# Hybrid attention and recurrent layer followed by a block-routed sixteen-expert MoE

A Trainium2 kernel in raw Bass, and a series of changes to it. Each change is traced through the code, then its result is given.

The kernel runs one layer on raw engine streams that counted semaphores alone order: split-precision projections, attention and a linear recurrence first, then routing, then an expert loop over `nblk` blocks of 32 rows, with `nblk` between 16 and 47. In that loop Pool gathers a block's rows into `xring`, PE transposes them and multiplies by the weights that SP refills in three slots, and the scalar and vector engines move results between PSUM and `xs`, `hsil`, `hT` and four `ysb` buffers. The scalar queue stores each `ysb` to `y_d` in DRAM with four DMAs that count on `y_st[q]`; the scalar and vector loops run in steps of four, so up to three steps lie past `nblk` and are fed by `pe.sem_inc(S[done], 3)`. Pool then waits for the whole of every `y_st[q]` and gathers each token's two expert rows, the first accumulated into `x1`, the second placed in `fin[t][2]`. `residual`, `moments` and `normalise` form the last layer norm, and SP stores `out`.

## The inputs

The reference program's inputs, by name, type and shape:

~~~text
x: float32 [1, 512, 1024]
c: float32 [1, 1024]
ada_w: float32 [1, 1024, 6144]
ada_b: float32 [1, 6144]
w_in: float32 [1, 1024, 5376]
attn_sink: float32 [1, 16]
rel_bias: float32 [32, 16]
conv_w: float32 [1, 4, 1024]
conv_b: float32 [1, 1024]
lru_wa: float32 [1, 8, 128, 128]
lru_ba: float32 [1, 1024]
lru_wx: float32 [1, 8, 128, 128]
lru_bx: float32 [1, 1024]
lru_lambda: float32 [1, 1024]
w_out: float32 [1, 1024, 1024]
ln1_g: float32 [1, 1024]
ln1_b: float32 [1, 1024]
router_w: float32 [1024, 16]
router_b: float32 [16]
moe_w_gate: float32 [1, 16, 1024, 512]
moe_w_up: float32 [1, 16, 1024, 512]
moe_w_down: float32 [1, 16, 512, 1024]
ln2_g: float32 [1, 1024]
ln2_b: float32 [1, 1024]
~~~

## The kernel

This version passes the check below. Parts that the changes do not touch are left out, as marked.

~~~python
import math
from contextlib import ExitStack
import numpy as np
import concourse.bass as bass
from concourse import mybir
ALU = mybir.AluOpType
ACT = mybir.ActivationFunctionType
AX = mybir.AxisListType
F32 = mybir.dt.float32
F32R = mybir.dt.float32r
I32 = mybir.dt.int32
U32 = mybir.dt.uint32
P = 128
D = 1024
KT = D // P
T = 512
NT = T // P
NQ, HD = 16, 64
WIN = 128
NBUCKET, MAXDIST = 32, 128
NE, GRP, EPG = 16, 4, 4
FF = 512
FT = FF // P
ALPHA = 2 ** 0.25
EPS = 1e-5
LRU_C = 8.0
MASKED = -1e30
COL_Q, COL_K, COL_V, COL_LX = 0, 1024, 1152, 1280
COL_LG, COL_GA, COL_GB = 2304, 3328, 4352
TILES = ([("k", 0, COL_K), ("v", 0, COL_V)]
# ... lines 31 to 35 left out
NPROJ = len(TILES)
AT = {(kind, i): s for s, (kind, i, _) in enumerate(TILES)}
NSLOT = NPROJ + 1
SPLITS = ([[s + 2] for s in range(39)] + [[41, 42], [43, 44], [45, 46], [47, 48], [49]])
NU = 16
START = [13 + (3 * n) // 2 for n in range(NU)]
UNIT_AT = {s: n for n, s in enumerate(START)}
# ... lines 43 to 45 left out
SUB = 32
NOVER = 31
NBLK = NE + NOVER
TCOL = NBLK + 5
NSLOTS = 3
C_ID, C_LOW, C_HOT, C_TOK, C_EXP, C_LT, C_GT, C_COLG, C_SEL, C_END = 0, 128, 256, 640, 644, 660, 676, 692, 693, 709
C_IOTA, C_ROW, C_FLIP = C_END, C_END + 64, C_END + 64 + P
FIRST, MORE, LAST, NUM = 0, NE, 2 * NE, 3 * NE
# ... lines 54 to 80 left out
def hybrid_layer(nc, x, c, ada_w, ada_b, w_in, attn_sink, rel_bias, conv_w, conv_b, lru_wa, lru_ba,
                 lru_wx, lru_bx, lru_lambda, w_out, ln1_g, ln1_b, router_w, router_b, moe_w_gate,
                 moe_w_up, moe_w_down, ln2_g, ln2_b, consts, out):
    def dram(name, shape, dt=F32):
        return nc.dram_tensor(name, shape, dt, kind="Internal").ap()
# ... lines 86 to 90 left out
    with ctx:
        base = 16512
        top = [base]
        def region(nbytes):
            at = top[0]
            top[0] += nbytes
            assert top[0] <= 229344, top[0]
            return at
        def at(offset, name, shape, dt=F32):
            size = 4 * int(np.prod(shape[1:]))
            assert offset + size <= 229344, name
            return nc.alloc_sbuf_tensor_at(name, shape, dt, offset=offset), offset + size
        KB = 1024
        R_S = region(5 * KB + 768)
        R_A = region(16 * KB)
        R_B = region(16 * KB)
        R_W = region(36 * KB)
        R_Q = region(16 * KB)
        R_U = region(32 * KB)
        R_Y = region(16 * KB)
        R_Z = region(32 * KB)
        R_T = region(38 * KB)
        def small(name, shape, dt=F32):
            t, end = at(small.at, name, shape, dt)
            small.at = (end + 31) // 32 * 32
            assert small.at <= R_A
            return t
# ... lines 118 to 214 left out
        def route(name, shape, dt=F32):
            t, route.at = at(route.at, name, shape, dt)
            route.at = (route.at + 31) // 32 * 32
            return t
# ... lines 219 to 283 left out
        psum = ctx.enter_context(nc.psum_tensor("psum", [P, 8, 512], F32))
# ... lines 285 to 287 left out
        XB = (1, 2, 3, 5)
        def sem(name):
            return ctx.enter_context(nc.semaphore(name))
# ... lines 291 to 316 left out
        S = {n: sem(n) for n in names}
# ... lines 318 to 325 left out
        def load_gate_up(sp, e, slot, half):
            ks = slice(4 * half, 4 * half + 4)
            for m, v in enumerate((wg_v, wu_v)):
                sp.dma_start(wgu[slot][m][:, ks, :], v[e][:, ks, :]).then_inc(gu_in[slot][half], 16)
        def load_down(sp, e, slot):
            for half in range(2):
                sp.dma_start(wdn[slot][:, 2 * half:2 * half + 2, :], wd_v[e][:, half, :, :]).then_inc(dn_in[slot], 16)
        @block.sync
        def _(sp):
# ... lines 335 to 339 left out
            def load_tile(t):
                if t >= 3:
                    sp.wait_ge(S["split_lo"], t - 2)
                if t < NPROJ:
                    col = TILES[t][2]
                    sp.dma_start(raw[t % 3][:, :].rearrange("p (k n) -> p k n", k=KT),
                                 w_in_v[:, :, col:col + P]).then_inc(raw_in[t % 3], 16)
                else:
                    k = t - NPROJ
                    sp.dma_start(raw[t % 3][:, :], w_out[0, k * P:(k + 1) * P, :]).then_inc(raw_in[t % 3], 16)
# ... lines 350 to 354 left out
            def load_bias(hg):
                if hg >= 2:
                    sp.wait_ge(S["logit_done"], 4 * (hg - 1))
                for par in range(2):
                    src = bass.AP(bias_vec_d.tensor, (4 * hg + par) * 384, [[1, P], [2 * 384, 2], [1, 256]])
                    sp.dma_start(bias[hg % 2][:, par, :, :], src).then_inc(bias_in[hg % 2], 16)
# ... lines 361 to 381 left out
            def row_of(i):
                return mod_flat[i * D:(i + 1) * D].partition_broadcast(P)
            sp.wait_ge(S["proj_ps"], NPROJ - 2)
            sp.dma_start(gate1r[:, :], row_of(0)).then_inc(rows_in, 16)
            sp.wait_ge(S["proj_ps"], NPROJ)
            for t in range(NT):
                sp.dma_start(x1[:, t, :], x[0, t * P:(t + 1) * P, :]).then_inc(x1_in, 16)
                if t == 0:
                    sp.dma_start(a2r[:, :], row_of(3)).then_inc(rows_in, 16)
                    sp.dma_start(b2r[:, :], row_of(1)).then_inc(rows_in, 16)
            sp.wait_ge(S["y_lo"], KT)
            load_gate_up(sp, 0, 0, 0)
# ... lines 394 to 397 left out
            for g in range(4):
                sp.dma_start(gate2c[32 * g:32 * g + 32, :],
                             mod_flat[2 * D + 256 * g:2 * D + 256 * g + 256].partition_broadcast(32)).then_inc(ln1_in, 16)
            load_gate_up(sp, 1, 1, 0)
            load_gate_up(sp, 1, 1, 1)
# ... lines 403 to 406 left out
            sp.wait_ge(S["logits_ps"], NT)
            sp.dma_start(g1r[:, :], ln1_g[0].partition_broadcast(P)).then_inc(ln1_in, 16)
            sp.dma_start(b1r[:, :], ln1_b[0].partition_broadcast(P)).then_inc(ln1_in, 16)
            load_gate_up(sp, 2, 2, 0)
            load_gate_up(sp, 2, 2, 1)
            load_down(sp, 2, 2)
            sp.wait_ge(S["ctrl_done"], 1)
            sp.wait_ge(S["wcol_ps"], 1)
            sp.dma_start(g2r[:, :], ln2_g[0].partition_broadcast(P)).then_inc(rows_in, 16)
            sp.dma_start(be2r[:, :], ln2_b[0].partition_broadcast(P)).then_inc(rows_in, 16)
            def refill(e, slot, last):
                sp.wait_ge(S["gu_ps"], last + 1)
                load_gate_up(sp, e, slot, 0)
                load_gate_up(sp, e, slot, 1)
                sp.wait_ge(S["d_ps"], last + 1)
                load_down(sp, e, slot)
            with sp.Fori(1, 5) as trip:
                for slot in range(NSLOTS):
                    last = sp.value_load(ctrl[0:1, bass.ds(3 * trip + (LAST + slot - 3), 1)], min_val=0, max_val=NBLK - 1)
                    refill(3 * trip + slot, slot, last)
            last = sp.value_load(ctrl[0:1, LAST + 12:LAST + 13], min_val=0, max_val=NBLK - 1)
            refill(15, 0, last)
            for t in range(NT):
                sp.wait_ge(S["fin_out"], t + 1)
                sp.dma_start(out[0, t * P:(t + 1) * P, :], fin[t][0][:, :]).then_inc(out_st, 16)
            sp.wait_ge(out_st, 16 * NT)
        @block.gpsimd
        def _(pool):
# ... lines 435 to 438 left out
            for n in range(NA2):
                j, half = n // 2, n % 2
                if n == A2_BUFS:
                    for h in range(2):
                        for g in range(4):
                            lo_ = 2 * D + (4 * h + g) * 512
                            gg = (g + 2 * h) % 4
                            pool.dma_start(adab2[32 * gg:32 * gg + 32, h, :],
                                           ada_b[0, lo_:lo_ + 512].partition_broadcast(32)).then_inc(late_in, 16)
                    for h, v in enumerate((ln1_g, ln1_b)):
                        for g in range(2):
                            pool.dma_start(ln1row[64 + 32 * g:96 + 32 * g, h, :],
                                           v[0, g * 512:(g + 1) * 512].partition_broadcast(32)).then_inc(late_in, 16)
                    pool.dma_start(rw[:, :, 0:NE], router_w.rearrange("(p k) e -> p k e", p=P)).then_inc(late_in, 16)
                    pool.dma_start(rbr[:, :], router_b.rearrange("(a e) -> a e", a=1)).then_inc(late_in, 16)
                if n >= A2_BUFS:
                    pool.wait_ge(S["ada2_used"], n - A2_BUFS + 1)
                pool.dma_start(ada2[n % A2_BUFS][:, :], ada_v[:, j, (2 + 2 * half) * D:(4 + 2 * half) * D])\
                    .then_inc(ada2_sem[n % A2_BUFS], 16)
            pool.wait_ge(S["ada2_used"], NA2)
            pool.memset(zrow[:, :], 0.0).then_inc(S["z_done"], 1)
            pool.wait_ge(S["z_done"], 1)
            for n in range(7):
                pool.dma_start(y_d[(NE + 4 * n) * SUB:(NE + 4 * n) * SUB + P, :], zrow[:, :]).then_inc(S["y_zero"], 16)
            for b, n in ((NBLK - 3, 4), (NBLK + 1, 3)):
                pool.dma_start(y_d[b * SUB:(b + n) * SUB, :], zrow[0:n * SUB, :]).then_inc(S["y_zero"], 16)
            pool.wait_ge(S["y_zero"], 16 * 9)
            for q in u2_st:
                pool.wait_ge(q, 16 * NT // 2)
            pool.wait_ge(S["idx_ready"], 1)
            def gather(par):
                pool.indirect_dma_start(xring[par][:, :], None, u2_g,
                                        bass.IndirectOffsetOnAxis(ap=idn[par][:, 0:1], axis=0)).then_inc(gath[par], 16)
            for par in range(2):
                pool.tensor_copy(idn[par][:, :], idx[:, par:par + 1]).then_inc(S["idn_done"], 1)
                pool.wait_ge(S["idn_done"], par + 1)
                gather(par)
            pool.wait_ge(S["ctrl_done"], 1)
            nblk = pool.value_load(ctrl[0:1, NUM:NUM + 1], min_val=NE, max_val=NBLK)
            with pool.Fori(0, nblk + 1, 2) as b:
                for par in range(2):
                    pool.wait_ge(gath[par], b * 8 + 16)
                    pool.wait_ge(S["xT_m_ps"], b + (par + 1))
                    pool.sem_inc(S["pool_went"], 1)
                    pool.tensor_copy(xgs[:, :], xring[par][:, :]).then_inc(S["xgs_rdy"], 1)
                    pool.tensor_copy(idn[par][:, :], idx[:, bass.ds(b + (par + 2), 1)]).then_inc(S["idn_done"], 1)
                    pool.wait_ge(S["xgs_rdy"], b + (par + 1))
                    pool.wait_ge(S["idn_done"], b + (par + 3))
                    pool.sem_inc(S["pool_went"], 1)
                    gather(par)
            for q in y_st:
                pool.wait_ge(q, ((nblk + 3) // 4) * 64 + 64)
            pool.sem_inc(S["pool_went"], 1)
            pool.wait_ge(S["x1_done"], NT)
            for t in range(NT):
                at_row = [bass.IndirectOffsetOnAxis(ap=yrow[:, r, t:t + 1], axis=0) for r in range(2)]
                pool.indirect_dma_start(x1[:, t, :], None, y_d, at_row[0], compute_op=ALU.add).then_inc(fgather[t], 16)
                pool.indirect_dma_start(fin[t][2][:, :], None, y_d, at_row[1]).then_inc(fgather[t], 16)
        @block.scalar
        def _(act):
            A = act.activation
            act.dma_start(ccol[:, :], c[0].rearrange("(p j) -> p j", j=8)).then_inc(small_in, 16)
            act.dma_start(cst[:, :], consts[:, 0:C_END]).then_inc(const_in, 16)
            for j, (a, b) in enumerate(((conv_w[0].rearrange("j (k p) -> (j k) p", p=P), 32),
                                        (conv_b[0].rearrange("(k p) -> k p", p=P), 8),
                                        (lru_ba[0].rearrange("(k p) -> k p", p=P), 8),
                                        (lru_bx[0].rearrange("(k p) -> k p", p=P), 8),
                                        (lru_lambda[0].rearrange("(k p) -> k p", p=P), 8))):
                r = (0, 32, 40, 48, 56)[j]
                act.dma_start(prm[r:r + b, :], a).then_inc(param_in, 16)
# ... lines 509 to 511 left out
            act.wait_ge(small_in, 16)
            A(tiny[:, 0, :], ccol[:, :], ACT.Exp, scale=-1.0).then_inc(S["exp_small"], 1)
            act.wait_ge(S["pcol_ps"], 1)
            A(pcol[:, :], bank[7][:, 0:64], ACT.Copy).then_inc(S["pcol_sb"], 1)
            act.wait_ge(S["dve_order"], 2)
            A(tiny[:, 1, :], tiny[:, 1, :], ACT.Exp).then_inc(S["exp_small"], 1)
            act.wait_ge(S["bvec_ps"], 1)
            A(bvec[:, :], psum[0:16, 6, 0:384], ACT.Copy).then_inc(S["bvec_sb"], 1)
            def split(t):
                act.wait_ge(raw_in[t % 3], 16 * (t // 3 + 1))
                if t < NPROJ:
                    if t >= 3:
                        act.wait_ge(S["proj_ps"], t - 2)
                        act.wait_ge(S["split_lo"], t - 2)
                    A(whi[t % 3][:, :, :], raw[t % 3][:, :].rearrange("p (k n) -> p k n", k=KT), ACT.Copy)\
                        .then_inc(S["split_hi"], 1)
                else:
                    k = t - NPROJ
                    act.wait_ge(mod2_out, 16 * 8)
                    act.wait_ge(S["y_zero"], 16 * 9)
                    if k >= 4:
                        act.wait_ge(S["o_ps"], NU)
                        act.wait_ge(S["gelu_done"], KT)
                    A(woh[k][:, :], raw[t % 3][:, :], ACT.Copy).then_inc(S["split_hi"], 1)
            act.wait_ge(S["mod1_sb"], 2)
            for k in range(KT):
                bias_, scale_ = mod1[:, k:k + 1], mod1[:, 8 + k:9 + k]
                if k % 2 == 1:
                    act.wait_ge(S["u_odd"], k // 2 + 1)
                    A(uh[:, k, :], uT[:, k, :], ACT.Copy).then_inc(S["u_hi"], 1)
                else:
                    act.wait_ge(S["xT_ps"], k + 1)
                    A(uh[:, k, :], bank[XB[k % 4]], ACT.Identity, bias=bias_, scale=scale_).then_inc(S["u_hi"], 1)
# ... lines 545 to 548 left out
            def evacuate(s):
# ... lines 550 to 567 left out
                elif kind == "gb":
# ... lines 569 to 571 left out
                    A(gt[i % 2][:, :], b, ACT.Tanh, scale=0.5).then_inc(S["evac"], 1)
                else:
                    act.wait_ge(S["yb_done"], min(KT, KT - 1 + i))
                    if i >= 2:
                        act.wait_ge(S["y_done"], i - 1)
                    A(gt[i % 2][:, :], b, ACT.Tanh, scale=0.5).then_inc(S["evac"], 1)
            for s in range(NPROJ + 2):
# ... lines 579 to 581 left out
                if n is not None:
# ... lines 583 to 585 left out
                    if n % 4 == 0:
                        A(ptb[:, :, :, 0, :], ptps[:, :, :, 0, :], ACT.Copy).then_inc(S["pt_sb"], 1)
                    else:
                        A(ptb[:, :, :, :, :], ptps[:, :, :, :, :], ACT.Copy).then_inc(S["pt_sb"], 1)
                i = s - 5
# ... lines 591 to 605 left out
                if s == 17:
                    act.wait_ge(S["m2_done"], KT)
                    A(yb[:, :, :], yb[:, :, :], ACT.Sqrt).then_inc(S["sqrt_done"], 1)
                if s in (6, 8):
                    h = 1 if s == 6 else 0
# ... lines 611 to 631 left out
                if n is not None:
                    act.wait_ge(S["logit_done"], n + 1)
                    hi = P if n % 4 == 0 else 256
                    for a in range(2):
                        for b in range(2):
# ... lines 637 to 644 left out
            def ln_sqrt(t):
                act.wait_ge(S["ln_sqrt_in"], t + 1)
                A(rstd[:, t:t + 1], aggr[:, t, 1:2], ACT.Sqrt, bias=epst[:, 0:1]).then_inc(S["ln_sqrt"], 1)
            def store_u2(t):
                act.wait_ge(S["u2_done"], t + 1)
                act.dma_start(u2_d[t * P:(t + 1) * P, :], u2[t % 2][:, :]).then_inc(u2_st[t % 2], 16)
            def u2_columns(t):
                if t >= 2:
                    act.wait_ge(S["part_ps"], t - 1)
                for half in range(2):
                    act.wait_ge(S["u2T_ps"], 2 * t + half + 1)
                    A(u2T[t % 2][:, 4 * half:4 * half + 4, :], bank[4 + half].rearrange("p (k n) -> p k n", k=4), ACT.Copy)\
                        .then_inc(S["u2T_sb"], 1)
            def logit_parts(t):
                act.wait_ge(S["part_ps"], t + 1)
                if t >= 1:
                    act.wait_ge(S["logits_ps"], t)
                A(lgT[:, :], bank[6][:, 128:256], ACT.Copy).then_inc(S["part_sb"], 1)
# ... lines 663 to 676 left out
            u2_columns(3)
            logit_parts(3)
            act.wait_ge(S["rt_exp_in"], 1)
            A(sc[:, :, :], lg_[:, :, :], ACT.Exp).then_inc(S["rt_exp"], 1)
            act.sem_inc(S["y_ev"], 1)
            for q in y_st:
                act.sem_inc(q, 64)
            act.wait_ge(S["rt_exp"], 1)
            A(tiny[:, 0, :], tiny[:, 0, :], ACT.Silu).then_inc(S["rt_exp"], 1)
            def gated(b):
                act.wait_ge(S["gu_ps"], b + 1)
                A(hsil[64:128, :], psum[0:64, 0, 0:256], ACT.Silu).then_inc(S["silu_done"], 1)
            def x_columns(b, again=True):
                act.wait_ge(S["xT_m_ps"], b + 2)
                if again:
                    act.wait_ge(S["xs_rdy"], b)
                A(xs[:, :, :, :], bank[1][:, 0:256].rearrange("p (c j i) -> p c j i", c=2, j=4), ACT.Copy)\
                    .then_inc(S["xs_rdy"], 1)
            def y_store(b, q):
                act.wait_ge(S["y_ev"], b + 2)
                for g in range(4):
                    act.dma_start(y_v[g, bass.ds(b * SUB, SUB), :], ysb[q][32 * g:32 * g + 32, :]).then_inc(y_st[q], 16)
            x_columns(0, again=False)
            for b in range(4):
                gated(b)
                x_columns(b + 1)
                if b >= 1:
                    y_store(b - 1, b - 1)
            act.wait_ge(S["ctrl_done"], 1)
            nblk = act.value_load(ctrl[0:1, NUM:NUM + 1], min_val=NE, max_val=NBLK)
            with act.Fori(4, nblk, 4) as b:
                for j in range(4):
                    gated(b + j)
                    x_columns(b + (j + 1))
                    y_store(b + (j - 1), (j - 1) % 4)
            quads = (nblk + 3) // 4
            y_store(quads * 4 - 1, 3)
            def moments(t):
                z, spare = fin[t][0][:, :], fin[t][1][:, :]
                act.wait_ge(S["fin_z"], t + 1)
                A(fsum[:, t, 1:2], fsum[:, t, 0:1], ACT.Copy, scale=-1.0 / D).then_inc(S["fin_s"], 1)
                act.wait_ge(S["fin_s"], 2 * t + 1)
                A(spare, z, ACT.Square, bias=fsum[:, t, 1:2], accum_out=fsum[:, t, 2:3]).then_inc(S["fin_s"], 1)
                act.wait_ge(S["fin_s"], 2 * t + 2)
                A(rstd[:, t:t + 1], fsum[:, t, 2:3], ACT.Sqrt, bias=epst[:, 0:1], scale=1.0 / D).then_inc(S["fin_sqrt"], 1)
            A(tiny[:, 1, :], tiny[:, 1, :], ACT.Sqrt).then_inc(S["rt_exp"], 1)
            for t in range(NT):
                moments(t)
        @block.vector
        def _(dve):
            V = nc.vector
            n_order = [0]
            def mark(ins):
                n_order[0] += 1
                ins.then_inc(S["dve_order"], 1)
                return n_order[0]
            def chain(ins):
                dve.wait_ge(S["dve_order"], mark(ins))
            V.memset(ones[:, :], 1.0).then_inc(S["setup_done"], 1)
            V.memset(rbs[NBUCKET:NBUCKET + 1, :], 1.0).then_inc(S["setup_done"], 1)
            V.memset(xpad[:, 0:3], 0.0).then_inc(S["setup_done"], 1)
            V.memset(rw[:, :, NE:32], 0.0).then_inc(S["setup_done"], 1)
            V.memset(epst[:, :], EPS).then_inc(S["setup_done"], 1)
            dve.wait_ge(S["pcol_sb"], 1)
            lam = pcol[:, 56:64]
            chain(V.tensor_scalar(tiny[:, 2, :], lam, -1.0, None, ALU.mult))
            chain(V.tensor_tensor(tiny[:, 1, :], tiny[:, 2, :], lam, ALU.min))
            dve.wait_ge(S["exp_small"], 1)
            chain(V.tensor_scalar(tiny[:, 0, :], tiny[:, 0, :], 1.0, None, ALU.add))
            chain(V.reciprocal(tiny[:, 0, :], tiny[:, 0, :]))
            V.tensor_tensor(cact[:, :], ccol[:, :], tiny[:, 0, :], ALU.mult).then_inc(S["c_done"], 1)
            dve.wait_ge(S["c_done"], 1)
            def split(t):
                dve.wait_ge(S["split_hi"], t + 1)
                if t < NPROJ:
                    r3 = raw[t % 3][:, :].rearrange("p (k n) -> p k n", k=KT)
                    V.tensor_tensor(wlo[t % 3][:, :, :], r3, whi[t % 3][:, :, :].bitcast(F32), ALU.subtract)\
                        .then_inc(S["split_lo"], 1)
                else:
                    k = t - NPROJ
                    V.tensor_tensor(wol[k][:, :], raw[t % 3][:, :], woh[k][:, :].bitcast(F32), ALU.subtract)\
                        .then_inc(S["split_lo"], 1)
# ... lines 759 to 767 left out
            def u_low(k):
                dve.wait_ge(S["u_hi"], k + 1)
                if k % 2 == 0:
                    dve.wait_ge(S["u_even"], k // 2 + 1)
                else:
                    dve.wait_ge(S["u_odd"], k // 2 + 1)
                V.tensor_tensor(ul[:, k, :], uT[:, k, :], uh[:, k, :].bitcast(F32), ALU.subtract).then_inc(S["u_lo"], 1)
# ... lines 775 to 784 left out
            dve.wait_ge(S["exp_small"], 2)
            chain(V.tensor_scalar(tiny[:, 3, :], tiny[:, 1, :], 2.0, None, ALU.add))
            chain(V.reciprocal(tiny[:, 3, :], tiny[:, 3, :]))
            chain(V.tensor_tensor(tiny[:, 3, :], tiny[:, 3, :], tiny[:, 1, :], ALU.mult))
            chain(V.tensor_tensor(tiny[:, 4, :], tiny[:, 3, :], tiny[:, 3, :], ALU.mult))
            chain(V.tensor_scalar(tiny[:, 5, :], tiny[:, 4, :], 1.0 / 19, 1.0 / 17, ALU.mult, ALU.add))
# ... lines 791 to 801 left out
            for s in range(NPROJ + 2):
                if s == A2_AT[-1] + 1:
                    dve.wait_ge(S["ada2_used"], NA2)
                    dve.wait_ge(late_in, 16 * 14)
                    for h in range(2):
                        V.tensor_tensor(mod2row[:, h, :], bank[2 + h], adab2[:, h, :], ALU.add).then_inc(S["mod2_raw"], 1)
# ... lines 808 to 913 left out
            def by_k(row):
                return row[:, :].rearrange("t (p k) -> t p k", k=KT)
            dve.wait_ge(rows_in, 16 * 3)
            dve.wait_ge(x1_in, 16 * NT)
            for t in range(NT):
# ... lines 919 to 946 left out
            mark(V.memset(mpre[:, 0, :], 0.0))
            dve.wait_ge(S["rt_exp"], 1)
            chain(V.tensor_reduce(red[:, 1, :], sc[:, :, :], AX.X, ALU.add))
            chain(V.reciprocal(red[:, 1, :], red[:, 1, :]))
# ... lines 951 to 983 left out
            def of_choice(out_, v4):
                chain(V.tensor_tensor(t128[:, :, :, :], r2[:, :, :, :], v4, ALU.mult))
                return mark(V.tensor_reduce(out_, t128[:, :, :, :], AX.X, ALU.add))
# ... lines 987 to 993 left out
            dve.wait_ge(S["dve_order"], k_cnt)
            k_ovc = mark(V.tensor_scalar(cntq[:, :], cnt[:, :], 1.0 / SUB, None, ALU.mult))
            chain(V.tensor_tensor(t128[:, :, :, :], r2[:, :, :, :], pos[:, :, :].unsqueeze(1).to_broadcast(two), ALU.mult))
            dve.wait_ge(iota_in, 16)
# ... lines 998 to 1004 left out
            dve.wait_ge(S["dve_order"], k_pr)
            k_wb = mark(V.tensor_scalar(prq[:, :, :], pr[:, :, :], 1.0 / SUB, None, ALU.mult))
            dve.wait_ge(S["dve_order"], k_ovc)
            k_ovi = mark(V.tensor_tensor_scan(ovi[:, :], ones[:, 0:NE], ovc[:, :], 0.0, ALU.mult, ALU.add))
# ... lines 1009 to 1020 left out
            dve.wait_ge(S["dve_order"], k_wb)
            k_pr = mark(V.scalar_tensor_tensor(pr[:, :, :], wb[:, :, :], -float(SUB), pr[:, :, :], ALU.mult, ALU.add))
            dve.wait_ge(S["dve_order"], k_first)
            k_fr = of_choice(fr[:, :, :], first.unsqueeze(1).unsqueeze(1).to_broadcast(two))
            dve.wait_ge(S["dve_order"], k_fr)
            chain(V.tensor_tensor(fr[:, :, :], fr[:, :, :], wb[:, :, :], ALU.add))
            for t in range(NT):
                for r in range(2):
                    mark(V.tensor_scalar(at_pos[:, r, t, :], iota[:, 64:64 + P], pr[:, r, t:t + 1], None, ALU.is_equal))
                    V.tensor_scalar(at_blk[:, r, t, :], iota[:, 0:TCOL], fr[:, r, t:t + 1], cst[:, C_TOK + t:C_TOK + t + 1],
                                    ALU.is_equal, ALU.mult).then_inc(S["onehots"], 1)
            mark(V.tensor_tensor(wtok[:, :, :], wr[:, :, :], wsum[:, :].unsqueeze(1).to_broadcast([P, 2, NT]), ALU.mult))
            mark(V.tensor_copy(ctrlf[:, MORE:MORE + NE], ovc[:, :]))
            mark(V.tensor_tensor(ctrlf[:, LAST:LAST + NE], ovi[:, :], ebc, ALU.add))
            chain(V.tensor_scalar(ctrlf[:, NUM:NUM + 1], ovi[:, NE - 1:NE], float(NE), None, ALU.add))
            V.tensor_copy(ctrl[:, :], ctrlf[:, :]).then_inc(S["ctrl_done"], 1)
            dve.wait_ge(S["idx_ps"], 1)
            V.tensor_scalar(idx[:, :], bank[7][:, 128:128 + TCOL], 4.0, cst[:, C_COLG:C_COLG + 1], ALU.mult, ALU.add)\
                .then_inc(S["idx_ready"], 1)
            for t in range(NT):
                for r in range(2):
                    V.tensor_scalar(at_w[:, r, t, :], iota[:, 0:TCOL], fr[:, r, t:t + 1], wtok[:, r, t:t + 1],
                                    ALU.is_equal, ALU.mult).then_inc(S["slotw"], 1)
            chain(V.tensor_scalar(yrf[:, :, :], fr[:, :, :], float(SUB), None, ALU.mult))
            chain(V.tensor_tensor(yrf[:, :, :], yrf[:, :, :], pr[:, :, :], ALU.add))
            chain(V.tensor_copy(yrow[:, :, :], yrf[:, :, :]))
            dve.wait_ge(S["wcol_ps"], 1)
            chain(V.tensor_copy(wcol[:, 0:TCOL], bank[7][:, 256:256 + TCOL]))
            def gate_times_up(b):
                dve.wait_ge(S["silu_done"], b + 1)
                V.tensor_tensor(h_sb[64:128, :], psum[64:128, 0, 0:256], hsil[64:128, :], ALU.mult).then_inc(S["h_done_m"], 1)
            def h_columns(b, again=True):
                dve.wait_ge(S["hT_ps"], b + 1)
                if again:
                    dve.wait_ge(S["hT_sb"], b)
                V.tensor_copy(hT[:, :, :, :], bank[2][:, 0:128].rearrange("p (c a i) -> p c a i", c=2, a=2))\
                    .then_inc(S["hT_sb"], 1)
            def settle(t):
                z = x1[:, t, :]
                chain(V.scalar_tensor_tensor(z, z, aggr[:, t, 0:1], g1r[:, :], ALU.subtract, ALU.mult))
                V.scalar_tensor_tensor(z, z, rstd[:, t:t + 1], b1r[:, :], ALU.mult, ALU.add).then_inc(S["x1_done"], 1)
            dve.wait_ge(ln1_in, 16 * 6)
            mark(V.tensor_scalar(rstd[:, :], rstd[:, :], ALPHA, None, ALU.mult))
            chain(V.tensor_scalar(b1r[:, :], b1r[:, :], ALPHA, None, ALU.mult))
            def y_weighted(b, q, stored):
                dve.wait_ge(S["d_ps"], b + 1)
                dve.wait_ge(y_st[q], stored)
                V.scalar_tensor_tensor(ysb[q][:, :], bank[3][:, 0:256], wcol[:, bass.ds(b, 1)], gate2c[:, :],
                                       ALU.mult, ALU.mult).then_inc(S["y_ev"], 1)
            settle(0)
            gate_times_up(0)
            for b in range(1, NT):
                h_columns(b - 1, again=b > 1)
                settle(b)
                gate_times_up(b)
                y_weighted(b - 1, b - 1, 64)
            nblk = dve.value_load(ctrl[0:1, NUM:NUM + 1], min_val=NE, max_val=NBLK)
            last = dve.value_load(ctrl[0:1, LAST + NE - 1:LAST + NE], min_val=NE - 1, max_val=NBLK - 1)
            with dve.Fori(NT, nblk, 4) as b:
                for j in range(4):
                    h_columns(b + (j - 1))
                    gate_times_up(b + j)
                    if j == 0:
                        y_weighted(b - 1, 3, b * 16)
                    else:
                        y_weighted(b + (j - 1), j - 1, b * 16 + 64)
            more_quads = last // 4
            h_columns(more_quads * 4 + 3)
            y_weighted(more_quads * 4 + 3, 3, more_quads * 64 + 64)
            dve.wait_ge(rows_in, 16 * 5)
            dve.wait_ge(S["x1_done"], NT)
            def residual(t):
                z, ya_, yb_ = fin[t]
                dve.wait_ge(fgather[t], 32)
                V.tensor_tensor_reduce(z[:, :], x1[:, t, :], yb_[:, :], 1.0, 0.0, ALU.add, ALU.add, fsum[:, t, 0:1])\
                    .then_inc(S["fin_z"], 1)
            def normalise(t):
                z, ya_, yb_ = fin[t]
                dve.wait_ge(S["fin_sqrt"], t + 1)
                chain(V.reciprocal(rstd[:, t:t + 1], rstd[:, t:t + 1]))
                chain(V.scalar_tensor_tensor(z[:, :], z[:, :], fsum[:, t, 1:2], g2r[:, :], ALU.add, ALU.mult))
                V.scalar_tensor_tensor(z[:, :], z[:, :], rstd[:, t:t + 1], be2r[:, :], ALU.mult, ALU.add)\
                    .then_inc(S["fin_out"], 1)
            residual(0)
            for t in range(NT):
                if t + 1 < NT:
                    residual(t + 1)
                normalise(t)
        @block.tensor
        def _(pe):
# ... lines 1111 to 1116 left out
            pe.wait_ge(S["pool_in"], 16 * 2)
            mmul(psum[0:NQ, 6, 0:384], rbs[:, :], cst[0:NBUCKET + 1, C_HOT:C_HOT + 384], start=True, stop=True)\
                .then_inc(S["bvec_ps"], 1)
            def modulate(j, weights, out_, done, turn=0):
                for g in range(4):
                    r = 32 * ((g + turn) % 4)
                    ins = mmul(out_[r:r + 32, :], cact[:, j:j + 1].to_broadcast([P, 32]),
                               weights[:, g * 512:(g + 1) * 512], start=(j == 0), stop=(j == 7))
                ins.then_inc(done, 1)
# ... lines 1126 to 1143 left out
            def project(s):
# ... lines 1145 to 1150 left out
                for k in range(KT):
                    if s == 0:
                        pe.wait_ge(S["u_lo"], k + 1)
                    mmul(bank[s % 2], h[:, k, :], uh[:, k, :], start=(k == 0), stop=False)
                    mmul(bank[s % 2], h[:, k, :], ul[:, k, :], start=False, stop=False)
                    ins = mmul(bank[s % 2], l[:, k, :], uh[:, k, :], start=False, stop=(k == KT - 1))
                ins.then_inc(S["proj_ps"], 1)
            for s in range(NPROJ):
# ... lines 1159 to 1172 left out
                if s == 5:
                    pe.wait_ge(S["v_sb"], 2)
                    mmul(bank[4], flip[:, :], tt[0][:, :], start=True, stop=True).then_inc(S["v_ps"], 1)
                if s in (5, 7):
                    h = 1 if s == 5 else 0
# ... lines 1178 to 1227 left out
                if 0 <= i < KT:
                    pe.wait_ge(S["conv_done"], i + 1)
                    pe.wait_ge(lruw_in, 32)
                    if i >= 1:
                        pe.wait_ge(S["er_done"], i)
                        pe.wait_ge(S["ti_done"], i)
                    mmul(bank[6], wax[:, 0, i, :], xc[i % 2][:, :], start=True, stop=True).then_inc(S["lr_ps"], 1)
                    mmul(bank[7], wax[:, 1, i, :], xc[i % 2][:, :], start=True, stop=True).then_inc(S["li_ps"], 1)
            def to_router(t):
                pe.wait_ge(S["u2_done"], t + 1)
                for half in range(2):
                    if t >= 1:
                        pe.wait_ge(S["u2T_sb"], 2 * t - 1 + half)
                    for k in range(4 * half, 4 * half + 4):
                        ins = nc.tensor.transpose(psum[:, 4 + half, (k % 4) * P:(k % 4 + 1) * P],
                                                  u2[t % 2][:, k * P:(k + 1) * P], ident)
                    ins.then_inc(S["u2T_ps"], 1)
            def logit_parts(t):
                if t == 0:
                    pe.wait_ge(late_in, 16 * 14)
                if t >= 1:
                    pe.wait_ge(S["part_sb"], t)
                for half in range(2):
                    pe.wait_ge(S["u2T_sb"], 2 * t + half + 1)
                    for g in range(4):
                        ins = mmul(psum[32 * g:32 * g + 32, 6, 128:256], rw[:, 4 * half + g, :], u2T[t % 2][:, 4 * half + g, :],
                                   start=(half == 0), stop=(half == 1), skip_group_check=True)
                ins.then_inc(S["part_ps"], 1)
            def logits(t):
                pe.wait_ge(S["part_sb"], t + 1)
                o_ = bank[6][:, t * NE:(t + 1) * NE]
                mmul(o_, ones[0:1, :], rbr[:, :], start=True, stop=False, skip_group_check=True)
                mmul(o_, lgT[:, :], cst[:, C_SEL:C_SEL + NE], start=False, stop=True, skip_group_check=True)\
                    .then_inc(S["logits_ps"], 1)
            def out_product(t, n, k):
                o_ = bank[2 * (t % 2) + n]
                a, b = yh[:, k, t * P:(t + 1) * P], yl[:, k, t * P:(t + 1) * P]
                cols = slice(n * 512, (n + 1) * 512)
                mmul(o_, a, woh[k][:, cols], start=(k == 0), stop=False)
                mmul(o_, a, wol[k][:, cols], start=False, stop=False)
                return mmul(o_, b, woh[k][:, cols], start=False, stop=(k == KT - 1))
# ... lines 1269 to 1310 left out
            def slot_weights():
                for t in range(NT):
                    for r in range(2):
                        pe.wait_ge(S["slotw"], 2 * t + r + 1)
                        ins = mmul(bank[7][:, 256:256 + TCOL], at_pos[:, r, t, :].bitcast(F32), at_w[:, r, t, :],
                                   start=(t == 0 and r == 0), stop=(t == NT - 1 and r == 1), skip_group_check=True)
                ins.then_inc(S["wcol_ps"], 1)
            slot_weights()
            def x_transpose(b):
                pe.wait_ge(S["xgs_rdy"], b + 1)
                for c in range(2):
                    ins = nc.tensor.transpose(bank[1][:, c * P:(c + 1) * P], xgs[:, c * P:(c + 1) * P], ident)
                ins.then_inc(S["xT_m_ps"], 1)
            def h_transpose(b):
                pe.wait_ge(S["h_done_m"], b + 1)
                pe.sem_inc(S["pe_went"], 1)
                for c in range(2):
                    ins = nc.tensor.transpose(bank[2][:, c * 64:(c + 1) * 64], h_sb[64:128, bass.ds(c, P, 2)],
                                              ident[64:128, 64:128])
                ins.then_inc(S["hT_ps"], 1)
            def gate_up(b, slot, landed=None):
                pe.wait_ge(S["xs_rdy"], b + 1)
                for k in range(KT):
                    if landed is not None and k % 4 == 0:
                        pe.wait_ge(gu_in[slot][k // 4], landed)
                    for g in range(4):
                        ins = mmul(psum[32 * g:32 * g + 32, 0, 0:256], xs[:, k % 2, k // 2, :],
                                   wgu[slot][g // 2][:, k, (g % 2) * 256:(g % 2) * 256 + 256],
                                   start=(k == 0), stop=(k == KT - 1))
                ins.then_inc(S["gu_ps"], 1)
            def down(b, slot, landed):
                pe.wait_ge(S["hT_sb"], b + 1)
                pe.wait_ge(S["y_ev"], b + 1)
                pe.wait_ge(dn_in[slot], landed)
                for k in range(FT):
                    for g in range(4):
                        ins = mmul(psum[32 * g:32 * g + 32, 3, 0:256], hT[:, k % 2, k // 2, :],
                                   wdn[slot][:, k, g * 256:(g + 1) * 256], start=(k == 0), stop=(k == FT - 1))
                ins.then_inc(S["d_ps"], 1)
            def more_blocks(first, more, slot, landed):
                with pe.If(more > 0):
                    with pe.Fori(0, more) as j:
                        b = first + 1 + j
                        h_transpose(b - 1)
                        gate_up(b, slot)
                        x_transpose(b + 1)
                        down(b - 1, slot, landed)
# ... lines 1358 to 1375 left out
            down(nblk - 1, 0, 32 * 6)
            pe.wait_ge(S["d_ps"], nblk)
            for done in ("gu_ps", "xT_m_ps", "hT_ps", "d_ps"):
                pe.sem_inc(S[done], 3)
_INS = ["x", "c", "ada_w", "ada_b", "w_in", "attn_sink", "rel_bias", "conv_w", "conv_b", "lru_wa", "lru_ba",
        "lru_wx", "lru_bx", "lru_lambda", "w_out", "ln1_g", "ln1_b", "router_w", "router_b", "moe_w_gate",
        "moe_w_up", "moe_w_down", "ln2_g", "ln2_b"]
def kernel(**inputs):
# ... lines 1384 to 1387 left out
    for name in _INS + ["consts"]:
        a = constants() if name == "consts" else np.ascontiguousarray(inputs[name])
        arrays[f"in_{name}_dram"] = a
        args.append(nc.dram_tensor(f"in_{name}_dram", a.shape, mybir.dt.from_np(a.dtype), kind="ExternalInput").ap())
    out = nc.dram_tensor("out_0_dram", (1, T, D), F32, kind="ExternalOutput").ap()
# ... lines 1393 to 1396 left out
~~~

## The check

Each version is built for the chip and then run in the instruction-level simulator with its race detector on. The run must end, and the outputs must be finite and agree with the reference within bounds. A version can fail by a data race (a PSUM bank conflict among them), a semaphore race, a deadlock, NaN or inf, wrong values, a read of memory that it has not written, or a refusal by the build. The simulator fills memory that was never written with NaN and refuses most reads of bytes that still belong to an earlier tile.

## Change 1, to the kernel above

~~~diff
--- before.py
+++ after.py
@@ -460,9 +460,8 @@
             pool.wait_ge(S["z_done"], 1)
             for n in range(7):
                 pool.dma_start(y_d[(NE + 4 * n) * SUB:(NE + 4 * n) * SUB + P, :], zrow[:, :]).then_inc(S["y_zero"], 16)
-            for b, n in ((NBLK - 3, 4), (NBLK + 1, 3)):
-                pool.dma_start(y_d[b * SUB:(b + n) * SUB, :], zrow[0:n * SUB, :]).then_inc(S["y_zero"], 16)
-            pool.wait_ge(S["y_zero"], 16 * 9)
+            pool.dma_start(y_d[(NBLK - 3) * SUB:(NBLK + 1) * SUB, :], zrow[:, :]).then_inc(S["y_zero"], 16)
+            pool.wait_ge(S["y_zero"], 16 * 8)
             for q in u2_st:
                 pool.wait_ge(q, 16 * NT // 2)
             pool.wait_ge(S["idx_ready"], 1)
@@ -487,13 +486,13 @@
                     pool.sem_inc(S["pool_went"], 1)
                     gather(par)
             for q in y_st:
-                pool.wait_ge(q, ((nblk + 3) // 4) * 64 + 64)
+                pool.wait_ge(q, ((nblk + 1) // 2) * 16 + 16)
             pool.sem_inc(S["pool_went"], 1)
             pool.wait_ge(S["x1_done"], NT)
             for t in range(NT):
-                at_row = [bass.IndirectOffsetOnAxis(ap=yrow[:, r, t:t + 1], axis=0) for r in range(2)]
-                pool.indirect_dma_start(x1[:, t, :], None, y_d, at_row[0], compute_op=ALU.add).then_inc(fgather[t], 16)
-                pool.indirect_dma_start(fin[t][2][:, :], None, y_d, at_row[1]).then_inc(fgather[t], 16)
+                for r in range(2):
+                    pool.indirect_dma_start(fin[t][1 + r][:, :], None, y_d,
+                                            bass.IndirectOffsetOnAxis(ap=yrow[:, r, t:t + 1], axis=0)).then_inc(fgather[t], 16)
         @block.scalar
         def _(act):
             A = act.activation
@@ -528,7 +527,7 @@
                 else:
                     k = t - NPROJ
                     act.wait_ge(mod2_out, 16 * 8)
-                    act.wait_ge(S["y_zero"], 16 * 9)
+                    act.wait_ge(S["y_zero"], 16 * 8)
                     if k >= 4:
                         act.wait_ge(S["o_ps"], NU)
                         act.wait_ge(S["gelu_done"], KT)
~~~

The change zeroes fewer blocks of `y_d` with matching `y_zero` waits, lowers the count awaited on each `y_st` semaphore, and gathers both expert rows into `fin[t][1]` and `fin[t][2]` without accumulating into `x1`. Two things are to be checked: whether the new `y_st` count is reached only after every store to `y_d` has landed, and whether `residual` adds `x1` and both gathered rows.

`y_store` issues four DMAs per block, each adding 16 to `y_st[q]`, on top of the opening `act.sem_inc(q, 64)`. With `quads = (nblk + 3) // 4`, every buffer is stored `quads` times and ends at 64 * quads + 64: 320 for `nblk` 16, 832 for 47. The new wait asks `((nblk + 1) // 2) * 16 + 16`, which is 144 and 400. The waits in `y_weighted` end at 64 * quads, one store short.

Between the Pool wait and the first gather stand only `pool.sem_inc(S["pool_went"], 1)` and the wait on `x1_done`, which `settle` completes before the vector engine's block loop. Stores run on the Activation queue, gathers on Pool's. The Trainium skill's "DMA: Bandwidth & Descriptors" lets only the full completion count order two DMAs, so the gather from `y_d` races with the last stores.

`residual` is untouched: it adds `x1[:, t, :]` and `yb_`, while `ya_`, now the first expert's row, enters no sum. That makes values wrong too, but values are compared only after the run has ended; the race is met first.

Verdict: it fails with a data race.

Result: the version failed with a data race.

~~~text
RaceCondition: Single-core race (core 0)
READ(y_d) without proper synchronization with prior op WRITE(y_d) that updates y_st0 to 656, but this READ only waited on y_st0 >= 640. Both are SDMA packets (numbered per (queue, engine) ring, over the whole run, in the order their producers registered them): prior is packets on HWDGE queue of Activation (qActDynamicHW) engines 0,1,2,3,4,5,6,7,8,9,10,11,12,13,14,15 (#159 on engine 0); current is packet #85 on SWDGE queue 0 (qPoolDynamic) engine 0: different DMA queues, and nothing but a waited semaphore orders packets across queues. Remedy: wait the earlier DMA's semaphore before issuing the  [cut]
[cut]
~~~

## Change 2, to the kernel above

~~~diff
--- before.py
+++ after.py
@@ -1044,50 +1044,32 @@
             chain(V.tensor_scalar(yrf[:, :, :], fr[:, :, :], float(SUB), None, ALU.mult))
             chain(V.tensor_tensor(yrf[:, :, :], yrf[:, :, :], pr[:, :, :], ALU.add))
             chain(V.tensor_copy(yrow[:, :, :], yrf[:, :, :]))
-            dve.wait_ge(S["wcol_ps"], 1)
-            chain(V.tensor_copy(wcol[:, 0:TCOL], bank[7][:, 256:256 + TCOL]))
             def gate_times_up(b):
                 dve.wait_ge(S["silu_done"], b + 1)
                 V.tensor_tensor(h_sb[64:128, :], psum[64:128, 0, 0:256], hsil[64:128, :], ALU.mult).then_inc(S["h_done_m"], 1)
-            def h_columns(b, again=True):
+            def h_columns(b):
                 dve.wait_ge(S["hT_ps"], b + 1)
-                if again:
-                    dve.wait_ge(S["hT_sb"], b)
                 V.tensor_copy(hT[:, :, :, :], bank[2][:, 0:128].rearrange("p (c a i) -> p c a i", c=2, a=2))\
                     .then_inc(S["hT_sb"], 1)
             def settle(t):
                 z = x1[:, t, :]
                 chain(V.scalar_tensor_tensor(z, z, aggr[:, t, 0:1], g1r[:, :], ALU.subtract, ALU.mult))
                 V.scalar_tensor_tensor(z, z, rstd[:, t:t + 1], b1r[:, :], ALU.mult, ALU.add).then_inc(S["x1_done"], 1)
-            dve.wait_ge(ln1_in, 16 * 6)
+            dve.wait_ge(ln1_in, 32)
             mark(V.tensor_scalar(rstd[:, :], rstd[:, :], ALPHA, None, ALU.mult))
             chain(V.tensor_scalar(b1r[:, :], b1r[:, :], ALPHA, None, ALU.mult))
-            def y_weighted(b, q, stored):
-                dve.wait_ge(S["d_ps"], b + 1)
-                dve.wait_ge(y_st[q], stored)
-                V.scalar_tensor_tensor(ysb[q][:, :], bank[3][:, 0:256], wcol[:, bass.ds(b, 1)], gate2c[:, :],
-                                       ALU.mult, ALU.mult).then_inc(S["y_ev"], 1)
             settle(0)
             gate_times_up(0)
             for b in range(1, NT):
-                h_columns(b - 1, again=b > 1)
+                h_columns(b - 1)
                 settle(b)
                 gate_times_up(b)
-                y_weighted(b - 1, b - 1, 64)
             nblk = dve.value_load(ctrl[0:1, NUM:NUM + 1], min_val=NE, max_val=NBLK)
-            last = dve.value_load(ctrl[0:1, LAST + NE - 1:LAST + NE], min_val=NE - 1, max_val=NBLK - 1)
-            with dve.Fori(NT, nblk, 4) as b:
-                for j in range(4):
-                    h_columns(b + (j - 1))
-                    gate_times_up(b + j)
-                    if j == 0:
-                        y_weighted(b - 1, 3, b * 16)
-                    else:
-                        y_weighted(b + (j - 1), j - 1, b * 16 + 64)
-            more_quads = last // 4
-            h_columns(more_quads * 4 + 3)
-            y_weighted(more_quads * 4 + 3, 3, more_quads * 64 + 64)
-            dve.wait_ge(rows_in, 16 * 5)
+            with dve.Fori(NT, nblk) as b:
+                h_columns(b - 1)
+                gate_times_up(b)
+            h_columns(nblk - 1)
+            dve.wait_ge(rows_in, 16 * 6)
             dve.wait_ge(S["x1_done"], NT)
             def residual(t):
                 z, ya_, yb_ = fin[t]
~~~

The change removes `wcol` and `y_weighted` from the vector engine, rolls its block loop into single steps, drops the `hT_sb` wait in `h_columns`, and alters the `ln1_in` and `rows_in` counts. Two things are to be checked: whether every `y_ev` count awaited by `down` and `y_store` is still produced, and whether the `ln1_in` and `rows_in` counts match the loads issued on them.

`y_ev` starts with `act.sem_inc(S["y_ev"], 1)`; the further increments came from `y_weighted`, one per call, and go with it. The total is now 1. `down(1, ...)` waits for 2, and so does `y_store(0, 0)`, so both starve.

`rows_in` gets `gate1r`, `a2r`, `b2r`, `g2r` and `be2r`, 80 in all, against the new 96. `ln1_in` gets four slices of `gate2c` and then `g1r` and `b1r`, 96 in all, against the new 32. Loads on the SP queue do not complete in FIFO order, and each posts its 16 in steps as its engines finish. So 32 can come from two `gate2c` slices, from `g1r` and `b1r`, or from a mix. When two slices supply it, the vector engine can go on to scale `b1r` and to read `g1r` in `settle(0)` before either has landed. That is a semaphore race on `ln1_in`.

It is met before the starvation. `dve.wait_ge(ln1_in, 32)` stands ahead of `gate_times_up(0)`, so no `down` has run yet, and a deadlock shows only once every engine has stopped.

Verdict: it fails with a semaphore race.

Result: the version failed with a semaphore race.

~~~text
SemaphoreRace: DVE (I-2797) waits for semaphore $140 ln1_in >= 32, which can be met by SP (I-381) (incremented it to 16), SP (I-382) (incremented it to 32) and also by SP (I-395) (incremented it to 80), SP (I-396) (incremented it to 96): on hardware the wait may pass after either.
~~~

## Change 3, to the kernel above

~~~diff
--- before.py
+++ after.py
@@ -449,7 +449,7 @@
                         for g in range(2):
                             pool.dma_start(ln1row[64 + 32 * g:96 + 32 * g, h, :],
                                            v[0, g * 512:(g + 1) * 512].partition_broadcast(32)).then_inc(late_in, 16)
-                    pool.dma_start(rw[:, :, 0:NE], router_w.rearrange("(p k) e -> p k e", p=P)).then_inc(late_in, 16)
+                    pool.dma_start(rw[:, :, 0:NE], router_w.rearrange("(k p) e -> p k e", p=P)).then_inc(late_in, 16)
                     pool.dma_start(rbr[:, :], router_b.rearrange("(a e) -> a e", a=1)).then_inc(late_in, 16)
                 if n >= A2_BUFS:
                     pool.wait_ge(S["ada2_used"], n - A2_BUFS + 1)
@@ -460,9 +460,8 @@
             pool.wait_ge(S["z_done"], 1)
             for n in range(7):
                 pool.dma_start(y_d[(NE + 4 * n) * SUB:(NE + 4 * n) * SUB + P, :], zrow[:, :]).then_inc(S["y_zero"], 16)
-            for b, n in ((NBLK - 3, 4), (NBLK + 1, 3)):
-                pool.dma_start(y_d[b * SUB:(b + n) * SUB, :], zrow[0:n * SUB, :]).then_inc(S["y_zero"], 16)
-            pool.wait_ge(S["y_zero"], 16 * 9)
+            pool.dma_start(y_d[(NBLK - 3) * SUB:(NBLK + 1) * SUB, :], zrow[:, :]).then_inc(S["y_zero"], 16)
+            pool.wait_ge(S["y_zero"], 16 * 8)
             for q in u2_st:
                 pool.wait_ge(q, 16 * NT // 2)
             pool.wait_ge(S["idx_ready"], 1)
@@ -487,13 +486,13 @@
                     pool.sem_inc(S["pool_went"], 1)
                     gather(par)
             for q in y_st:
-                pool.wait_ge(q, ((nblk + 3) // 4) * 64 + 64)
+                pool.wait_ge(q, ((nblk + 1) // 2) * 16 + 16)
             pool.sem_inc(S["pool_went"], 1)
             pool.wait_ge(S["x1_done"], NT)
             for t in range(NT):
-                at_row = [bass.IndirectOffsetOnAxis(ap=yrow[:, r, t:t + 1], axis=0) for r in range(2)]
-                pool.indirect_dma_start(x1[:, t, :], None, y_d, at_row[0], compute_op=ALU.add).then_inc(fgather[t], 16)
-                pool.indirect_dma_start(fin[t][2][:, :], None, y_d, at_row[1]).then_inc(fgather[t], 16)
+                for r in range(2):
+                    pool.indirect_dma_start(fin[t][1 + r][:, :], None, y_d,
+                                            bass.IndirectOffsetOnAxis(ap=yrow[:, r, t:t + 1], axis=0)).then_inc(fgather[t], 16)
         @block.scalar
         def _(act):
             A = act.activation
@@ -528,7 +527,7 @@
                 else:
                     k = t - NPROJ
                     act.wait_ge(mod2_out, 16 * 8)
-                    act.wait_ge(S["y_zero"], 16 * 9)
+                    act.wait_ge(S["y_zero"], 16 * 8)
                     if k >= 4:
                         act.wait_ge(S["o_ps"], NU)
                         act.wait_ge(S["gelu_done"], KT)
@@ -686,17 +685,15 @@
             def gated(b):
                 act.wait_ge(S["gu_ps"], b + 1)
                 A(hsil[64:128, :], psum[0:64, 0, 0:256], ACT.Silu).then_inc(S["silu_done"], 1)
-            def x_columns(b, again=True):
+            def x_columns(b):
                 act.wait_ge(S["xT_m_ps"], b + 2)
-                if again:
-                    act.wait_ge(S["xs_rdy"], b)
                 A(xs[:, :, :, :], bank[1][:, 0:256].rearrange("p (c j i) -> p c j i", c=2, j=4), ACT.Copy)\
                     .then_inc(S["xs_rdy"], 1)
             def y_store(b, q):
                 act.wait_ge(S["y_ev"], b + 2)
                 for g in range(4):
                     act.dma_start(y_v[g, bass.ds(b * SUB, SUB), :], ysb[q][32 * g:32 * g + 32, :]).then_inc(y_st[q], 16)
-            x_columns(0, again=False)
+            x_columns(0)
             for b in range(4):
                 gated(b)
                 x_columns(b + 1)
@@ -719,7 +716,6 @@
                 A(spare, z, ACT.Square, bias=fsum[:, t, 1:2], accum_out=fsum[:, t, 2:3]).then_inc(S["fin_s"], 1)
                 act.wait_ge(S["fin_s"], 2 * t + 2)
                 A(rstd[:, t:t + 1], fsum[:, t, 2:3], ACT.Sqrt, bias=epst[:, 0:1], scale=1.0 / D).then_inc(S["fin_sqrt"], 1)
-            A(tiny[:, 1, :], tiny[:, 1, :], ACT.Sqrt).then_inc(S["rt_exp"], 1)
             for t in range(NT):
                 moments(t)
         @block.vector
@@ -1049,10 +1045,8 @@
             def gate_times_up(b):
                 dve.wait_ge(S["silu_done"], b + 1)
                 V.tensor_tensor(h_sb[64:128, :], psum[64:128, 0, 0:256], hsil[64:128, :], ALU.mult).then_inc(S["h_done_m"], 1)
-            def h_columns(b, again=True):
+            def h_columns(b):
                 dve.wait_ge(S["hT_ps"], b + 1)
-                if again:
-                    dve.wait_ge(S["hT_sb"], b)
                 V.tensor_copy(hT[:, :, :, :], bank[2][:, 0:128].rearrange("p (c a i) -> p c a i", c=2, a=2))\
                     .then_inc(S["hT_sb"], 1)
             def settle(t):
@@ -1070,12 +1064,11 @@
             settle(0)
             gate_times_up(0)
             for b in range(1, NT):
-                h_columns(b - 1, again=b > 1)
+                h_columns(b - 1)
                 settle(b)
                 gate_times_up(b)
                 y_weighted(b - 1, b - 1, 64)
             nblk = dve.value_load(ctrl[0:1, NUM:NUM + 1], min_val=NE, max_val=NBLK)
-            last = dve.value_load(ctrl[0:1, LAST + NE - 1:LAST + NE], min_val=NE - 1, max_val=NBLK - 1)
             with dve.Fori(NT, nblk, 4) as b:
                 for j in range(4):
                     h_columns(b + (j - 1))
@@ -1084,15 +1077,16 @@
                         y_weighted(b - 1, 3, b * 16)
                     else:
                         y_weighted(b + (j - 1), j - 1, b * 16 + 64)
-            more_quads = last // 4
-            h_columns(more_quads * 4 + 3)
-            y_weighted(more_quads * 4 + 3, 3, more_quads * 64 + 64)
+            quads = (nblk + 3) // 4
+            h_columns(quads * 4 - 1)
+            y_weighted(quads * 4 - 1, 3, quads * 64)
             dve.wait_ge(rows_in, 16 * 5)
             dve.wait_ge(S["x1_done"], NT)
             def residual(t):
                 z, ya_, yb_ = fin[t]
                 dve.wait_ge(fgather[t], 32)
-                V.tensor_tensor_reduce(z[:, :], x1[:, t, :], yb_[:, :], 1.0, 0.0, ALU.add, ALU.add, fsum[:, t, 0:1])\
+                chain(V.tensor_tensor(z[:, :], ya_[:, :], yb_[:, :], ALU.add))
+                V.tensor_tensor_reduce(z[:, :], z[:, :], x1[:, t, :], 1.0, 0.0, ALU.add, ALU.add, fsum[:, t, 0:1])\
                     .then_inc(S["fin_z"], 1)
             def normalise(t):
                 z, ya_, yb_ = fin[t]
~~~

The change loads `router_w` in `(k p)` order, alters the `y_zero` and `y_st` counts, gathers both rows into `fin`, drops waits in `x_columns` and `h_columns`, and sums three terms in `residual`. Two things are to be checked: whether each row of `rw` meets its own column of `u2T`, and whether the awaited `y_st` count covers every store to `y_d` before the gathers.

In `logit_parts`, `rw[:, 4 * half + g, :]` meets `u2T[t % 2][:, 4 * half + g, :]`, summed over partitions. The kernel that passes holds `router_w` row 8p + k at partition p, chunk k; the diff leaves `u2` and `u2T` alone and puts row 128k + p there. The two agree only where 7p = 127k, at (0, 0) and (127, 7), so 1022 of 1024 rows meet another channel. The scores are wrong, but outputs are compared only after the run.

Each `y_store` adds 4 * 16 = 64 to `y_st[q]`, which starts from 64. Buffer 0 is stored once before the scalar loop and once in each of its `quads` - 1 trips, so it ends at 64 * quads + 64. Pool asks `((nblk + 1) // 2) * 16 + 16`: for `nblk` 32 that is 272 against 576. The last wait on buffer 0 in `y_weighted` asks 64 * quads, which leaves the final four DMAs uncovered, and `x1_done` is complete before the vector loop starts.

The gathers therefore read `y_d` on the Pool queue while Activation's last stores are unordered with them. This data race stops the run before any value is compared.

Verdict: it fails with a data race.

Result: the version failed with a data race.

~~~text
RaceCondition: Single-core race (core 0)
READ(y_d) without proper synchronization with prior op WRITE(y_d) that updates y_st0 to 592, but this READ only waited on y_st0 >= 576. Both are SDMA packets (numbered per (queue, engine) ring, over the whole run, in the order their producers registered them): prior is packets on HWDGE queue of Activation (qActDynamicHW) engines 0,1,2,3,4,5,6,7,8,9,10,11,12,13,14,15 (#143 on engine 0); current is packet #83 on SWDGE queue 0 (qPoolDynamic) engine 0: different DMA queues, and nothing but a waited semaphore orders packets across queues. Remedy: wait the earlier DMA's semaphore before issuing the  [cut]
[cut]
~~~

## Change 4, to the kernel above

~~~diff
--- before.py
+++ after.py
@@ -491,9 +491,9 @@
             pool.sem_inc(S["pool_went"], 1)
             pool.wait_ge(S["x1_done"], NT)
             for t in range(NT):
-                at_row = [bass.IndirectOffsetOnAxis(ap=yrow[:, r, t:t + 1], axis=0) for r in range(2)]
-                pool.indirect_dma_start(x1[:, t, :], None, y_d, at_row[0], compute_op=ALU.add).then_inc(fgather[t], 16)
-                pool.indirect_dma_start(fin[t][2][:, :], None, y_d, at_row[1]).then_inc(fgather[t], 16)
+                for r in range(2):
+                    pool.indirect_dma_start(fin[t][1 + r][:, :], None, y_d,
+                                            bass.IndirectOffsetOnAxis(ap=yrow[:, r, t:t + 1], axis=0)).then_inc(fgather[t], 16)
         @block.scalar
         def _(act):
             A = act.activation
@@ -686,17 +686,15 @@
             def gated(b):
                 act.wait_ge(S["gu_ps"], b + 1)
                 A(hsil[64:128, :], psum[0:64, 0, 0:256], ACT.Silu).then_inc(S["silu_done"], 1)
-            def x_columns(b, again=True):
+            def x_columns(b):
                 act.wait_ge(S["xT_m_ps"], b + 2)
-                if again:
-                    act.wait_ge(S["xs_rdy"], b)
                 A(xs[:, :, :, :], bank[1][:, 0:256].rearrange("p (c j i) -> p c j i", c=2, j=4), ACT.Copy)\
                     .then_inc(S["xs_rdy"], 1)
             def y_store(b, q):
                 act.wait_ge(S["y_ev"], b + 2)
                 for g in range(4):
                     act.dma_start(y_v[g, bass.ds(b * SUB, SUB), :], ysb[q][32 * g:32 * g + 32, :]).then_inc(y_st[q], 16)
-            x_columns(0, again=False)
+            x_columns(0)
             for b in range(4):
                 gated(b)
                 x_columns(b + 1)
@@ -719,7 +717,6 @@
                 A(spare, z, ACT.Square, bias=fsum[:, t, 1:2], accum_out=fsum[:, t, 2:3]).then_inc(S["fin_s"], 1)
                 act.wait_ge(S["fin_s"], 2 * t + 2)
                 A(rstd[:, t:t + 1], fsum[:, t, 2:3], ACT.Sqrt, bias=epst[:, 0:1], scale=1.0 / D).then_inc(S["fin_sqrt"], 1)
-            A(tiny[:, 1, :], tiny[:, 1, :], ACT.Sqrt).then_inc(S["rt_exp"], 1)
             for t in range(NT):
                 moments(t)
         @block.vector
@@ -1049,10 +1046,8 @@
             def gate_times_up(b):
                 dve.wait_ge(S["silu_done"], b + 1)
                 V.tensor_tensor(h_sb[64:128, :], psum[64:128, 0, 0:256], hsil[64:128, :], ALU.mult).then_inc(S["h_done_m"], 1)
-            def h_columns(b, again=True):
+            def h_columns(b):
                 dve.wait_ge(S["hT_ps"], b + 1)
-                if again:
-                    dve.wait_ge(S["hT_sb"], b)
                 V.tensor_copy(hT[:, :, :, :], bank[2][:, 0:128].rearrange("p (c a i) -> p c a i", c=2, a=2))\
                     .then_inc(S["hT_sb"], 1)
             def settle(t):
@@ -1070,12 +1065,11 @@
             settle(0)
             gate_times_up(0)
             for b in range(1, NT):
-                h_columns(b - 1, again=b > 1)
+                h_columns(b - 1)
                 settle(b)
                 gate_times_up(b)
                 y_weighted(b - 1, b - 1, 64)
             nblk = dve.value_load(ctrl[0:1, NUM:NUM + 1], min_val=NE, max_val=NBLK)
-            last = dve.value_load(ctrl[0:1, LAST + NE - 1:LAST + NE], min_val=NE - 1, max_val=NBLK - 1)
             with dve.Fori(NT, nblk, 4) as b:
                 for j in range(4):
                     h_columns(b + (j - 1))
@@ -1084,15 +1078,16 @@
                         y_weighted(b - 1, 3, b * 16)
                     else:
                         y_weighted(b + (j - 1), j - 1, b * 16 + 64)
-            more_quads = last // 4
-            h_columns(more_quads * 4 + 3)
-            y_weighted(more_quads * 4 + 3, 3, more_quads * 64 + 64)
+            quads = (nblk + 3) // 4
+            h_columns(quads * 4 - 1)
+            y_weighted(quads * 4 - 1, 3, quads * 64)
             dve.wait_ge(rows_in, 16 * 5)
             dve.wait_ge(S["x1_done"], NT)
             def residual(t):
                 z, ya_, yb_ = fin[t]
                 dve.wait_ge(fgather[t], 32)
-                V.tensor_tensor_reduce(z[:, :], x1[:, t, :], yb_[:, :], 1.0, 0.0, ALU.add, ALU.add, fsum[:, t, 0:1])\
+                chain(V.tensor_tensor(z[:, :], ya_[:, :], yb_[:, :], ALU.add))
+                V.tensor_tensor_reduce(z[:, :], z[:, :], x1[:, t, :], 1.0, 0.0, ALU.add, ALU.add, fsum[:, t, 0:1])\
                     .then_inc(S["fin_z"], 1)
             def normalise(t):
                 z, ya_, yb_ = fin[t]
~~~

The change gathers both expert rows into `fin`, sums them with `x1` in `residual`, drops same-engine waits in `x_columns` and `h_columns`, removes a `tiny` Sqrt, and derives the vector tail from `nblk`. Two things are to be checked: whether successive writes of `xs` and `hT` stay ordered, including steps past `nblk`, and whether `fin[t][1]` is free when its gather lands.

In the scalar stream `gated(b)` precedes `x_columns(b + 1)`. It waits for `gu_ps` at b + 1, raised by the end of `gate_up(b)`, which itself waited for `xs_rdy` at b + 1. On the vector engine `y_weighted(b - 1)` precedes `h_columns(b)`; its `d_ps` wait at b means that `down(b - 1)` is done, and that waited for `hT_sb` at b. Both dropped waits are implied.

Past `nblk` at most three steps run, fed by `pe.sem_inc(S[done], 3)` after `d_ps` has reached `nblk`. PE reads neither tile again and each step copies an unchanged bank, so no value depends on their order; the dropped waits are not implied there, but no such step runs where `nblk` is a multiple of four. The tail block `quads * 4 - 1` is the one that the scalar tail stores.

Pool gathers after every `y_st[q]` holds 64 * quads + 64. The last store follows the last `y_weighted`, whose `d_ps` wait at 4 * quads covers the last `down`. The next writer of `fin[t][1]`, the Square in `moments(t)`, waits for `fin_z`, raised after `chain` has awaited the read of `ya_`.

Verdict: it passes the check.

Result: the version passed the check.

## Change 5, to the kernel above

~~~diff
--- before.py
+++ after.py
@@ -491,9 +491,9 @@
             pool.sem_inc(S["pool_went"], 1)
             pool.wait_ge(S["x1_done"], NT)
             for t in range(NT):
-                at_row = [bass.IndirectOffsetOnAxis(ap=yrow[:, r, t:t + 1], axis=0) for r in range(2)]
-                pool.indirect_dma_start(x1[:, t, :], None, y_d, at_row[0], compute_op=ALU.add).then_inc(fgather[t], 16)
-                pool.indirect_dma_start(fin[t][2][:, :], None, y_d, at_row[1]).then_inc(fgather[t], 16)
+                for r in range(2):
+                    pool.indirect_dma_start(fin[t][1 + r][:, :], None, y_d,
+                                            bass.IndirectOffsetOnAxis(ap=yrow[:, r, t:t + 1], axis=0)).then_inc(fgather[t], 16)
         @block.scalar
         def _(act):
             A = act.activation
@@ -719,7 +719,6 @@
                 A(spare, z, ACT.Square, bias=fsum[:, t, 1:2], accum_out=fsum[:, t, 2:3]).then_inc(S["fin_s"], 1)
                 act.wait_ge(S["fin_s"], 2 * t + 2)
                 A(rstd[:, t:t + 1], fsum[:, t, 2:3], ACT.Sqrt, bias=epst[:, 0:1], scale=1.0 / D).then_inc(S["fin_sqrt"], 1)
-            A(tiny[:, 1, :], tiny[:, 1, :], ACT.Sqrt).then_inc(S["rt_exp"], 1)
             for t in range(NT):
                 moments(t)
         @block.vector
@@ -1092,7 +1091,8 @@
             def residual(t):
                 z, ya_, yb_ = fin[t]
                 dve.wait_ge(fgather[t], 32)
-                V.tensor_tensor_reduce(z[:, :], x1[:, t, :], yb_[:, :], 1.0, 0.0, ALU.add, ALU.add, fsum[:, t, 0:1])\
+                chain(V.tensor_tensor(z[:, :], ya_[:, :], yb_[:, :], ALU.add))
+                V.tensor_tensor_reduce(z[:, :], z[:, :], x1[:, t, :], 1.0, 0.0, ALU.add, ALU.add, fsum[:, t, 0:1])\
                     .then_inc(S["fin_z"], 1)
             def normalise(t):
                 z, ya_, yb_ = fin[t]
~~~

The change gathers both expert rows into `fin[t][1]` and `fin[t][2]`, makes `residual` add them before adding `x1`, and removes the `tiny` Sqrt ahead of `moments`. Two things are to be checked: whether `fin[t][1]` is free from the gather's start until `residual` has read it, and whether every remaining wait on `rt_exp` is satisfied without the removed increment.

Pool's wait on `y_st` keeps its full count, 64 + 64 * quads, so every store has landed when a gather starts. The last store waited for the final `y_weighted`, which waited for `d_ps` at 4 * quads, not less than `nblk`; the expert matmuls are over by then. Both gathers of token tile t add 16 to `fgather[t]`, and `residual(t)` waits for 32. It adds `ya_` and `yb_` into `z` under `chain`; the semaphore is needed, since the Trainium skill's "VectorE: DVE Perf Modes" says that the drain alone does not protect a read after a write. The second instruction adds `x1[:, t, :]` and raises `fin_z`. `moments(t)` overwrites `fin[t][1]` as `spare` only after `fin_z` reaches t + 1, when `ya_` has been read.

`rt_exp` is raised by the Exp on `sc`, by the Silu on `tiny[:, 0, :]`, and third by the removed Sqrt. The waits `act.wait_ge(S["rt_exp"], 1)` and `dve.wait_ge(S["rt_exp"], 1)` ask 1, which the Exp supplies. `moments` takes `fin`, `fsum` and `epst` as inputs, not `tiny`, so no result depends on the removed activation.

Verdict: it passes the check.

Result: the version passed the check.
